# A change to a kernel

A Trainium2 kernel in Tile. Each change is traced through the code before it is run; then its result is given, and at the end why.

## The inputs

From the reference program:

~~~python
D_MODEL = 1024
BATCH = 1
SEQ = 512
DEPTH = 2
N_A = DEPTH // 2
N_B = DEPTH - N_A
CONV_WIDTH = 31
N_HEADS = 8
HEAD_DIM = 64
V_DIM = 2 * HEAD_DIM
QK_WIDTH = 2 * N_HEADS * HEAD_DIM
V_WIDTH = N_HEADS * V_DIM
N_BUCKETS = 32
MAX_DISTANCE = 128
Q_BLOCK = 128
N_EXPERTS = 16
N_GROUPS = 4
EXPERTS_PER_GROUP = N_EXPERTS // N_GROUPS
TOP_K = 2
D_EXPERT = 512
ALPHA = (2.0 * DEPTH) ** 0.25
BETA = (8.0 * DEPTH) ** -0.25
LN_EPS = 1e-5
kernel_name = "yoco_conformer_diffattn_grouped_moe"
_drawn_inputs = setup_inputs
def setup_inputs(seed: int = 0) -> dict:
    key = jax.random.key(seed)
    ks = jax.random.split(key, 32)
    nrm = jax.random.normal
    D, f32 = D_MODEL, jnp.float32
    w_kv_k = nrm(ks[9], (D, QK_WIDTH), f32) * D ** -0.5
    w_kv_v = nrm(ks[10], (D, V_WIDTH), f32) * D ** -0.5 * BETA
    return {
        "x": nrm(ks[0], (BATCH, SEQ, D), f32),
        "a_w_pw1": nrm(ks[1], (N_A, D, 2 * D), f32) * D ** -0.5,
        "a_b_pw1": 0.02 * nrm(ks[2], (N_A, 2 * D), f32),
        "a_w_dw": nrm(ks[3], (N_A, CONV_WIDTH, D), f32) * CONV_WIDTH ** -0.5,
        "a_b_dw": 0.02 * nrm(ks[4], (N_A, D), f32),
        "a_ln_g": 1.0 + 0.02 * nrm(ks[5], (N_A, D), f32),
        "a_ln_b": 0.02 * nrm(ks[6], (N_A, D), f32),
        "a_w_pw2": nrm(ks[7], (N_A, D, D), f32) * D ** -0.5 * BETA,
        "a_b_pw2": 0.02 * nrm(ks[8], (N_A, D), f32),
        "w_kv": jnp.concatenate([w_kv_k, w_kv_v], axis=1),
        "b_w_q": nrm(ks[11], (N_B, D, QK_WIDTH), f32) * D ** -0.5,
        "b_lambda": 0.1 * nrm(ks[12], (N_B, 4, HEAD_DIM), f32),
        "b_subln_g": 1.0 + 0.02 * nrm(ks[13], (N_B, V_DIM), f32),
        "b_w_o": nrm(ks[14], (N_B, V_WIDTH, D), f32) * V_WIDTH ** -0.5 * BETA,
        "rel_bias": 0.5 * nrm(ks[15], (N_BUCKETS, N_HEADS), f32),
        "ln_mix_g": 1.0 + 0.02 * nrm(ks[16], (DEPTH, D), f32),
        "ln_mix_b": 0.02 * nrm(ks[17], (DEPTH, D), f32),
        "ln_ffn_g": 1.0 + 0.02 * nrm(ks[18], (DEPTH, D), f32),
        "ln_ffn_b": 0.02 * nrm(ks[19], (DEPTH, D), f32),
        "router_w": nrm(ks[20], (D, N_EXPERTS), f32) * D ** -0.5,
        "router_bias": 0.01 * nrm(ks[21], (N_EXPERTS,), f32),
        "moe_w_gate": nrm(ks[22], (DEPTH, N_EXPERTS, D, D_EXPERT), f32) * D ** -0.5,
        "moe_w_up": nrm(ks[23], (DEPTH, N_EXPERTS, D, D_EXPERT), f32) * D ** -0.5,
        "moe_w_down": nrm(ks[24], (DEPTH, N_EXPERTS, D_EXPERT, D), f32) * D_EXPERT ** -0.5 * BETA,
    }
def setup_inputs(seed=0):
    import zlib
    import numpy as np
    out = dict(_drawn_inputs(seed))
    spreads = {}
    factors = {'a_b_pw1': 3.638, 'b_subln_g': 4.482}
    for name, (base, spread) in spreads.items():
        noise = np.random.default_rng([zlib.crc32(name.encode()), seed]).standard_normal(out[name].shape)
        drawn = base * np.exp(spread * noise) if base else spread * noise
        out[name] = __import__('jax').numpy.asarray(drawn.astype(out[name].dtype))
    for name, factor in factors.items():
        out[name] = (out[name] * factor).astype(out[name].dtype)
    return out
~~~

## The kernel

This version passes the check below. Parts that the changes do not touch are left out, as marked.

~~~python
import itertools
import math
from contextlib import ExitStack
import numpy as np
import concourse.bass as bass
import concourse.tile as tile
from concourse import mybir
from concourse._compat import with_exitstack
F32 = mybir.dt.float32
F32R = mybir.dt.float32r
F16 = mybir.dt.float16
I32 = mybir.dt.int32
AF = mybir.ActivationFunctionType
ALU = mybir.AluOpType
ET = mybir.EngineType
AX = mybir.AxisListType
PSUM = bass.MemoryType.PSUM
DRAM = bass.MemoryType.DRAM
P = 128
D = 1024
T = 512
NT = T // P
KC = D // P
TAPS = 31
HEADS = 8
E = 16
NG = 4
F = 512
EPS = 1e-5
ALPHA = 4.0 ** 0.25
# ... lines 31 to 37 stand in the diff
SEGS = {0: "G31", 1: "V31", 2: "V31", 3: "G31", 4: "V31", 5: "V31", 6: "P20 V11", 7: "P16 G6 V9"}
SEG_ORDER = (0, 1, 2, 3, 4, 5, 6, 7)
# ... lines 40 to 44 left out
W2_SLOT = (2, 3, 0, 1)
W2_LOW = "VVVVGGGG"
# ... lines 47 to 56 stand in the diff
    p = np.arange(P)
    c[:, C_ID:C_ID + P] = np.eye(P)
    c[:, C_TRI:C_TRI + P] = (p[:, None] < p[None, :])
    c[:, C_IOTA:C_IOTA + P] = p[None, :] + 1
    c[:, C_TID:C_TID + NT] = p[:, None] + P * np.arange(NT)[None, :]
# ... lines 62 to 69 stand in the diff
    large = 16 + (np.log(nf / 16) / math.log(8.0) * 16).astype(np.int32)
    bucket = np.where(n < 16, n, np.minimum(large, 31))
    oh = np.zeros((33, L_REL), np.float32)
# ... lines 73 to 79 left out
class Plan:
# ... lines 81 to 83 left out
    def add(self, eng, cost, fn, reads=(), writes=(), prio=0):
        i = len(self.todo)
        after = set()
        for k in reads:
            after.add(self.writer.get(k))
            self.readers.setdefault(k, set()).add(i)
        for k in writes:
            after.add(self.writer.get(k))
            after |= self.readers.pop(k, set())
            self.writer[k] = i
        after -= {None, i}
        self.todo.append((eng, cost, fn, after, (prio, i)))
    def run(self):
# ... lines 97 to 105 left out
        while ready:
            at, _, i = min((max(free.get(self.todo[i][0], 0.0), begin[i]), self.todo[i][4], i) for i in ready)
            ready.remove(i)
            eng, cost, fn, _, prio = self.todo[i]
# ... lines 110 to 121 left out
class Halves:
    def __init__(self, tiles):
        self.tiles = tiles
    def __getitem__(self, at):
        p, k, *rest = at
        if isinstance(k, slice):
            return self.tiles[k.start // 4][(p, slice(0, 4), *rest)]
        return self.tiles[k // 4][(p, k % 4, *rest)]
class Later:
    def __init__(self, get):
        self.get = get
# ... lines 133 to 136 left out
        self.buf, self.at = buf, 0
    def tile(self, shape):
        n = math.prod(shape[1:])
        v = self.buf[0:shape[0], self.at:self.at + n]
        self.at += n
        return v.rearrange("p (a b) -> p a b", b=shape[2]) if len(shape) == 3 else v
@with_exitstack
def trunk(ctx: ExitStack, tc, x, a_w_pw1, a_b_pw1, a_w_dw, a_b_dw, a_ln_g, a_ln_b, a_w_pw2, a_b_pw2,
# ... lines 145 to 148 left out
    V, A, G, S, PE = nc.vector, nc.scalar, nc.gpsimd, nc.sync, nc.tensor
    uid = [0]
    def nm(s):
        uid[0] += 1
        return f"{s}_{uid[0]}"
    cp = ctx.enter_context(tc.tile_pool(name="cp", bufs=1))
    ring = ctx.enter_context(tc.tile_pool(name="ring", bufs=1, reuse_waits="tile"))
    wide = ctx.enter_context(tc.tile_pool(name="wide", bufs=1, reuse_waits="tile"))
    pst = ExitStack()
    psum = {}
    def psum_plan(**tags):
        pst.close()
        p = pst.enter_context(tc.tile_pool(name=nm("ps"), bufs=1, space=PSUM, reuse_waits="tile"))
# ... lines 162 to 167 left out
        return p.tile(shape, F32, tag=tag, name=nm(tag), bufs=n)
    def bank(shape):
        return pbank("mm", shape)
    def tbank(shape):
        return pbank("tp", shape)
    psum_plan(all=8)
    nxt, under_way = {}, []
    home, far = (ring, "raw", RAW), (wide, "c", 4)
    ways = [[home]]
    def load(src, shape, queue=None):
# ... lines 178 to 181 left out
        raw = pool.tile(shape, F32, tag=tag, name=nm("raw"), bufs=n)
        to = [(raw[:, i], part) for i, part in enumerate(src)] if isinstance(src, (list, tuple)) else [(raw, src)]
        ins = [queue.dma_start(*t).ins for t in to]
        if len(under_way) >= IN_FLIGHT:
            for i in ins:
                tc.add_manual_dep(i, under_way[-IN_FLIGHT].name, mybir.DependencyInfo(
# ... lines 188 to 199 left out
    def slots(pool):
        out = []
        for t in ("hi", "lo"):
            near = [ring.tile([P, 1024], F32R, tag=t, name=nm(t), bufs=4) for _ in range(4)]
            far = [pool.tile([P, 2048], F32, tag="c", name=nm(t), bufs=4).bitcast(F32R) for _ in range(2)]
            out.append([near[0:2], near[2:4]] + [[f[:, 0:1024], f[:, 1024:2048]] for f in far])
        return out
    def piece(src, shape):
        return parts(load(src, shape))
# ... lines 209 to 211 left out
    def dense_pieces(w, c0, get=piece):
        v = w[:, c0:c0 + 512].rearrange("(h j p) c -> h p j c", h=2, p=P)
        return [get(v[h], [P, 4, 512]) for h in range(2)]
    def mm3(acc, sh, sl, mh, ml, first, last):
        PE.matmul(acc, sh, mh, start=first, stop=False)
        PE.matmul(acc, sh, ml, start=False, stop=False)
        return PE.matmul(acc, sl, mh, start=False, stop=last).ins
    xs = [dr.tile([T, D], F32, name=f"xs{i}") for i in range(2)]
    x1 = dr.tile([T, D], F32, name="x1")
    ys = [dr.tile([T, D], F32, name=f"ys{i}") for i in range(2)]
# ... lines 222 to 232 stand in the diff
    V.memset(ones, 1.0)
    zero = cp.tile([P, 1], F32, name="zero")
    V.memset(zero, 0.0)
# ... lines 236 to 244 stand in the diff
    def rstd_of(dst, var, n, scale=None, eps=EPS):
        t = cp.tile([P, 8], F32, tag="rs_t", name=nm("rs_t"), bufs=4)
        if scale is None:
# ... lines 248 to 269 left out
    def transpose_tokens(dsts, src, strided, get=tbank):
# ... lines 271 to 287 left out
    def negated_logits(l, dst, pl, mv, rs):
        _, gains, shifts = rterms[l]
        V.scalar_tensor_tensor(dst, gains, mv[:, 0:1], pl, op0=ALU.mult, op1=ALU.subtract)
        V.scalar_tensor_tensor(dst, dst, rs[:, 0:1], shifts, op0=ALU.mult, op1=ALU.subtract)
    def t4(name, shape, dt=F32):
        return cp.tile(shape, dt, tag=name, name=nm(name))
    def load_sigmoid(after):
        A.activation(cp.tile([P, 1], F32, tag="sgl", name=nm("sgl")), after, AF.Sigmoid)
# ... lines 296 to 300 left out
        aff, sel, o1, pos, msk, rank, gs, gr = (R[k] for k in ("aff", "sel", "o1", "pos", "msk", "rank", "gs", "gr"))
# ... lines 302 to 345 left out
        V.tensor_scalar(pad, ips, 0.0, 4096.0, op0=ALU.is_equal, op1=ALU.mult)
        V.scalar_tensor_tensor(ix, ips, -1.0, pad, op0=ALU.add, op1=ALU.add)
    def select_tasks(plan, b, R, z, zk, banks, late):
# ... lines 349 to 365 left out
        if k == NT - 1:
            ips = R["pc"][:, NT, E:E + 1]
            def find():
                for c in range(NT):
                    PE.matmul(ips, late["oh1"][:, c], tidp[:, c:c + 1], start=(c == 0), stop=(c == NT - 1))
# ... lines 371 to 377 left out
    def route_gates(R):
        g, m1 = R["o1"], t4("gm1", [P, NT, 1])
        V.tensor_tensor(g, R["aff"], R["msk"], op=ALU.mult)
        V.tensor_reduce(m1, g, axis=AX.X, op=ALU.add)
# ... lines 382 to 388 stand in the diff
            V.tensor_scalar(g, g, 4096.0, None, op0=ALU.mult)
            V.tensor_copy(gp[:, :, :, k], g)
        R["gp"] = gp
        cnt = R["cnt"]
        nb = t4("nb", [P, E])
        nb2 = t4("nb2", [P, E])
        V.tensor_scalar(nb, cnt, float(P), None, op0=ALU.is_gt)
# ... lines 396 to 406 stand in the diff
        with ExitStack() as st:
            mp = st.enter_context(tc.tile_pool(name=f"moe{l}", bufs=2, reuse_waits="tile"))
            under_way.clear()
            ways.append([*order[2:4], order[-1], *order[4:], *order[:2]])
            st.callback(ways.pop)
# ... lines 412 to 419 stand in the diff
                ix = mp.tile([P, 4], I32, tag="ix", name=nm("ix"), bufs=8)
                rows_of(ix[:, :n], pad[:, :n], ips)
                return ix
            def slot_gates(gps, n):
                sg = mp.tile([P, 4], F32, tag="sgate", name=nm("sgate"), bufs=8)
                t = mp.tile([P, 4], F32, tag="sgt", name=nm("sgt"))
                V.tensor_scalar(t[:, :n], gps[:, :, 2], 2.0 ** -24, None, op0=ALU.mult)
                V.scalar_tensor_tensor(t[:, :n], gps[:, :, 1], 2.0 ** -12, t[:, :n], op0=ALU.mult, op1=ALU.add)
# ... lines 428 to 437 stand in the diff
                return xg
            def transposed(xg):
                xh = mp.tile([P, KC, P], F32R, tag="xgh", name=nm("xgh"))
                xl = mp.tile([P, KC, P], F32R, tag="xgl", name=nm("xgl"))
                transpose_tokens(lambda h, pt: split(xh[:, 4 * h:4 * h + 4], xl[:, 4 * h:4 * h + 4], pt), xg, True)
                return xh, xl
            def halves_in(w, get=piece):
                if isinstance(w, list):
# ... lines 446 to 456 stand in the diff
                    if h and between:
                        between()
                    for j in range(4):
                        k = 4 * h + j
                        wh, wl = w[h][j // 2]
                        mm3(acc, xh[:, k], xl[:, k], wh[:, j % 2], wl[:, j % 2], k == 0, k == KC - 1)
                return acc
            def gated(w, xT, between=None):
                g = project(*xT, halves_in(w), between)
                sg = mp.tile([P, F], F32, tag="sg", name=nm("sg"), bufs=1)
                A.activation(sg, g, AF.Silu)
# ... lines 468 to 476 stand in the diff
                hv = hh.rearrange("t (p j) -> t j p", j=4)
                pt = tbank([P, 4, P])
                for j in range(4):
                    PE.transpose(pt[:, j], hv[:, j], ident)
                split(hT, hL, pt)
# ... lines 482 to 488 stand in the diff
                        wh, wl = wdp[h][j]
                        k = 2 * h + j
                        for n in range(2):
                            c = slice(n * 512, (n + 1) * 512)
# ... lines 493 to 499 left out
            rows, gate = {}, {}
            def find_rows(es, ohs):
                ips = tbank([P, len(es)])
                for k, e in enumerate(es):
                    if e not in ohs:
                        ohs[e] = onehot(R["pos"][:, :, e:e + 1])
                    for b in range(NT):
                        PE.matmul(ips[:, k:k + 1], ohs[e][:, b], tidp[:, b:b + 1], start=(b == 0), stop=(b == NT - 1))
# ... lines 508 to 529 stand in the diff
                V.tensor_tensor(pin, pre, nb, op=ALU.add)
                s1 = t("ovs1", [P, E])
                V.tensor_scalar(s1, pre, float(j), None, op0=ALU.is_le)
# ... lines 533 to 544 stand in the diff
                hot_b = hot[:, None, :].to_broadcast([P, NT, E])
                w3 = t("ovw3", [P, NT, E])
                pj = t("ovpj", [P, NT, 1])
                V.tensor_tensor(w3, R["pos"], hot_b, op=ALU.mult)
# ... lines 549 to 553 left out
                    V.tensor_tensor(w3, R["gp"][:, :, :, k], hot_b, op=ALU.mult)
                    V.tensor_reduce(gj32[:, :, k:k + 1], w3, axis=AX.X, op=ALU.add)
                V.tensor_copy(gj, gj32)
                oh = onehot(pj)
                ips = tbank([P, 1])
                gps = tbank([P, 1, 3])
                for b in range(NT):
                    PE.matmul(ips, oh[:, b], tidp[:, b:b + 1], start=(b == 0), stop=(b == NT - 1))
                for b in range(NT):
                    PE.matmul(gps[:, 0], oh[:, b], gj[:, b], start=(b == 0), stop=(b == NT - 1))
# ... lines 564 to 641 stand in the diff
        r = pool.tile([P, D], F32, tag="cr", name=nm("cr"), bufs=4)
        S.dma_start(r, ysrc[P * tb:P * (tb + 1)])
        layer_norm(r, g_bc, b_bc, EPS / ALPHA ** 2)
        return r
    def out_norm(l, st):
        p = st.enter_context(tc.tile_pool(name=f"on{l}", bufs=1, reuse_waits="tile"))
# ... lines 648 to 655 left out
    def rows_out(plan, l, b, z, zk, acc, turned, logit, rx, norm, last=False):
        add = plan.add
# ... lines 658 to 686 left out
        for n in range(2):
            zv = lambda n=n: z[:, zs[n]]
            if last and n == 0:
# ... lines 690 to 693 left out
                def rest(zv=zv, n=n):
# ... lines 695 to 705 left out
    def pick_room(plan, R, more, keys):
        def take():
            pool, tag, n = more[2]
            R["xT0"] = pool.tile([P, 2, KC, P], F32R, tag=tag, name=nm("xT0"), bufs=n)
        plan.add("NONE", 0, take, [], keys + ["xT0"])
    def first_parts(plan, pieces):
        for i in range(2):
            for u in range(4):
                def part(k, u=u, i=i):
                    if not u and not k:
                        raw_of[i], pieces[i] = pieces[i], []
                    if u % 2 == 0 and not k:
                        pieces[i].append([ring.tile([P, 2, 512], F32R, tag=t, name=nm(t), bufs=4) for t in ("hi", "lo")])
# ... lines 719 to 722 left out
                    return G.tensor_tensor(lo, src, hi.bitcast(F32), op=ALU.subtract)
                keys = [("hi", i, u // 2), ("lo", i, u // 2)]
                plan.add("ACT", .5, lambda part=part: part(0), [], [("raw", i), *keys], 3)
                plan.add("POOL", 1.25, lambda part=part: part(1), [], [("raw", i), keys[1]], 3)
# ... lines 727 to 736 stand in the diff
    wT = ma.tile([P, KC, 32], F32, name="wT")
    wTh = ma.tile([P, KC, 32], F32R, name="wTh")
    wTl = ma.tile([P, KC, 32], F32R, name="wTl")
    sig = ma.tile([P, T], F32, name="sig")
    hh = [ma.tile([P, T + TAPS - 1], F32R, name=nm("hh")) for _ in range(2)]
    hl = [ma.tile([P, T + TAPS - 1], F32R, name=nm("hl")) for _ in range(2)]
    prod = [ma.tile([P, T], F32, name=nm("prod")) for _ in range(3)]
    yb = [more0[1][0].tile([P, 4, T], F32, tag="b", name=nm("yconv"), bufs=2) for _ in range(2)]
    y = [yb[c // 4][:, c % 4] for c in range(KC)]
    raws = [ring.tile([P, 2048], F32, tag="raw", name=nm("raw"), bufs=RAW) for _ in range(4)]
# ... lines 747 to 751 left out
    sums = cp.tile([P, 4, E], F32, name="gsum")
# ... lines 753 to 762 left out
    add = plan.add
# ... lines 764 to 923 left out
    groups = iter([(his[i][u], los[i][u], ("hi", i, u), ("lo", i, u)) for i in range(2) for u in range(2)]
                  + [tuple(t.tiles[i // 2].rearrange("p k t -> p (k t)")[:, 1024 * (i % 2):1024 * (i % 2 + 1)] for t in (xh, xl))
                     + (("A", i), ("A", 4 + i)) for i in range(4)])
# ... lines 927 to 935 left out
        at, w = None, 0
# ... lines 937 to 1038 left out
    late = {"nr": cp.tile([P, 1], F32, name="nr0")}
    def change():
        ma_stack.close()
        mb = mb_stack.enter_context(tc.tile_pool(name="m0b", bufs=1, reuse_waits="tile"))
        more0[0] = (sm0.enter_context(raw_pool("right")), "a", 2)
        late.update(g=mb.tile([P, D], F32, name="g0"), b=mb.tile([P, D], F32, name="b0"))
        late.update({("rx", i): mb.tile([P, KC, P], F32, name=nm("rxT")) for i in range(2)})
        late["oh0"] = mb.tile([P, NT, P], F32, name=nm("oh0"))
        late["rel"] = mb.tile([33, HEADS], F32, name="rel")
        late["rh"] = mb.tile([P, 2, L_REL], F32, name="rh")
        late["oh1"] = late["rh"][:, 0, 0:256].bitcast(F16).rearrange("p (a b) -> p a b", b=P)
# ... lines 1050 to 1084 left out
    R = {}
# ... lines 1086 to 1091 left out
    for b in rx:
# ... lines 1093 to 1098 left out
        if b == 3:
            pick_room(plan, R, more0, [(t, c) for t in ("sh", "sl") for c in range(4)])
        if b >= 2:
            for c in {2: (0, 1, 2), 3: (3,)}[b]:
# ... lines 1103 to 1111 stand in the diff
        if m < 2:
            S.dma_start(raw, w.rearrange("(p j) f -> p j f", j=KC)[:, 4 * (i % 2):4 * (i % 2) + 4])
        else:
            S.dma_start(raw.rearrange("p a b -> p (a b)").rearrange("p (j d) -> p j d", j=2),
                        w.rearrange("(p j) d -> p j d", j=4)[:, 2 * (i % 2):2 * (i % 2) + 2])
        first0.append(raw)
# ... lines 1118 to 1144 stand in the diff
    sm0.close()
    spv, spk = raw_pool("right"), raw_pool("right")
    spv, spk = (sm1.enter_context(p) for p in (spv, spk))
# ... lines 1148 to 1151 left out
    obp = obs.enter_context(tc.tile_pool(name="m1v", bufs=1, side="right", reuse_waits="tile"))
    ob = [obp.tile([P, HEADS, P], F32, name=f"ob{i}") for i in rx]
    xp = xst.enter_context(tc.tile_pool(name="m1x", bufs=1, side="right", reuse_waits="tile"))
    xh = xp.tile([P, KC, T], F32R, name="xh1")
# ... lines 1156 to 1162 stand in the diff
    lg = cp.tile([P, NT, E], F32, tag="lg", name=nm("lg"))
    late = {"nr": cp.tile([P, 1], F32, name="nr1")}
    plan = Plan()
    add = plan.add
# ... lines 1167 to 1172 left out
    def qk_piece(name, j):
        def get(raw):
            dst = raw.rearrange("p (m k c) -> p m k c", m=2, k=KC)
            v = qk_w[name].rearrange("(k p) (m c) -> m p k c", p=P, m=2)
            for m in range(2):
                S.dma_start(dst[:, m], v[m][:, :, P * j:P * (j + 1)])
        return get
    pieces = [("V", 0, 0), ("V", 0, 1), ("K", 0), ("Q", 0), ("K", 1), ("Q", 1), ("V", 1, 0), ("V", 1, 1),
              ("K", 2), ("Q", 2), ("K", 3), ("Q", 3), ("O", 0, 0), ("O", 0, 1), ("O", 1, 0), ("O", 1, 1)]
    slot = {p: i % 4 for i, p in enumerate(pieces)}
    def weight_load(p):
        s = slot[p]
        get = {"V": lambda: out_piece(w_kv, D + 512 * p[1], p[2]), "O": lambda: out_piece(b_w_o[0], 512 * p[1], p[2]),
               "K": lambda: qk_piece("kT", p[1]), "Q": lambda: qk_piece("qT", p[1])}[p[0]]()
        add("SP", 2.91, lambda: get(flat(raws[s])), [], [("raw", s)])
    def weight_parts(p, low):
        s = slot[p]
        for u in range(2):
            v = slice(1024 * u, 1024 * (u + 1))
            split_tasks(plan, his[s][u], los[s][u], flat(raws[s])[:, v], 1024, ("hi", s, u), ("lo", s, u),
# ... lines 1193 to 1199 stand in the diff
        okeys = [("ob", b, j) for j in range(4)]
# ... lines 1201 to 1206 stand in the diff
        st = cp.tile([P, 2, 6], F32, tag="ln_st", name=nm("ln_st"), bufs=4)
        mv = cp.tile([P, 2], F32, tag="ln_mv", name=nm("ln_mv"), bufs=4)
# ... lines 1209 to 1245 left out
    def change():
        cst_.close()
        sb0.close()
        dp = sm1.enter_context(raw_pool())
        more1.append((dp, "d", 2))
        at = ats.enter_context(tc.tile_pool(name="m1a", bufs=1, reuse_waits="tile"))
        late["bias"], pp = (dp.tile([P, 4, 512], F32, tag="d", name=nm("d"), bufs=2) for _ in range(2))
        late["bias"] = late["bias"].rearrange("p a (b c) -> p (a b) c", c=2 * P)
        late["p"] = [[pp[:, 2 * m + i] for i in range(2)] for m in range(2)]
        late["aT"] = [at.tile([P, 4, P], F32, name=nm("aT")) for _ in range(2)]
        late["oh0"] = late["aT"][0]
        late["oh1"] = late["aT"][1].rearrange("p a b -> p (a b)")[:, 0:256].bitcast(F16).rearrange("p (a b) -> p a b", b=P)
        late["junk"] = [at.tile([P, P], F32, name=nm("junk")) for _ in range(2)]
# ... lines 1259 to 1278 left out
        for i, (name, sc) in enumerate((("K", 1.0), ("Q", 0.125))):
# ... lines 1280 to 1299 left out
        nb = min(nk, 2 * P)
# ... lines 1301 to 1303 left out
        sc = [bk[s0 + m] for m in range(2)]
# ... lines 1305 to 1354 left out
    def attend(j, rows=tuple(reversed(rx))):
# ... lines 1356 to 1381 left out
    def change_x():
        xst.close()
        ot = xst.enter_context(tc.tile_pool(name="m1o", bufs=1, side="right", reuse_waits="tile"))
        late["oh"] = [ot.tile([P, KC, P], F32R, name=nm("oTh")) for _ in range(2)]
        late["ol"] = [ot.tile([P, KC, P], F32R, name=nm("oTl")) for _ in range(2)]
        late.update(g=ot.tile([P, D], F32, name="g1"), b=ot.tile([P, D], F32, name="b1"))
# ... lines 1388 to 1436 left out
    R = {}
# ... lines 1438 to 1440 left out
        select_tasks(plan, b, R, Later(lambda b=b: zt(b)), ("z", b), [(v4(bk[n]), ("bk", n)) for n in range(2)], late)
    first1 = []
    def first_load(i):
        pool, tag, n = order1()[i % 13]
        raw = pool.tile([P, 4, F], F32, tag=tag, name=nm("raw"), bufs=n)
        m, e = FIRST[i // 2]
        w = (moe_w_gate, moe_w_up, moe_w_down)[m][1, e]
        if m < 2:
            S.dma_start(raw, w.rearrange("(p j) f -> p j f", j=KC)[:, 4 * (i % 2):4 * (i % 2) + 4])
        else:
            S.dma_start(raw.rearrange("p a b -> p (a b)").rearrange("p (j d) -> p j d", j=2),
                        w.rearrange("(p j) d -> p j d", j=4)[:, 2 * (i % 2):2 * (i % 2) + 2])
        first1.append(raw)
    def order1():
        return [more1[0], more1[1], home, home, home, home, more1[1], more1[0]] + [far] * 4 + [more1[2]]
    where = [[("vv", 0, b) for b in rx], [("kq", 0, a, m) for a in range(2) for m in range(2)]] \
# ... lines 1457 to 1464 left out
    with tc.manual_schedule(engines={ET.PE, ET.DVE, ET.Activation, ET.Pool, ET.SP}):
# ... lines 1466 to 1476 left out
    add = plan.add
    cb = sb1.enter_context(tc.tile_pool(name="cmb1", bufs=1, reuse_waits="tile"))
    rows = [cb.tile([P, D], F32, name=f"cr{b}") for b in rx]
# ... lines 1480 to 1506 left out
    with tc.manual_schedule(engines={ET.PE, ET.DVE, ET.Activation, ET.Pool, ET.SP}):
# ... lines 1508 to 1515 left out
def kernel(**inputs):
# ... lines 1517 to 1520 left out
    cst, relhot = shape_constants()
    for name in _INS + ["cst", "relhot"]:
        a = np.ascontiguousarray({"cst": cst, "relhot": relhot}[name] if name in ("cst", "relhot") else inputs[name])
        arrays[f"in_{name}"] = a
        args.append(nc.dram_tensor(f"in_{name}", a.shape, mybir.dt.from_np(a.dtype), kind="ExternalInput").ap())
    args.append(nc.dram_tensor("out", (1, T, D), F32, kind="ExternalOutput").ap())
# ... lines 1527 to 1530 left out
~~~

## The check

Each version is built for the chip and then run in the instruction-level simulator with its race detector on. The run must end, and the outputs must be finite and agree with the reference within bounds. A version can fail by a data race, a semaphore race, a deadlock, NaN or inf, wrong values, a read of memory that it has not written, or a refusal by the build. The simulator fills memory that was never written with NaN and refuses most reads of bytes that still belong to an earlier tile. Tile gives a tile its slot at its first write; tiles of one tag take their slots in the order in which the code first writes them, while other ready work may be reordered; a deadlock over slots is found when the kernel is built.

## Change 1, to the kernel above

~~~diff
--- before.py
+++ after.py
@@ -31,7 +31,7 @@
 LAM0 = 0.8 - 0.6 * math.exp(-0.3 * 1)
 BIG = 1.0e30
 MAX_EXTRA = 7
-FIRST = ((0, 0), (1, 0), (0, 1), (2, 0), (1, 1), (0, 2), (2, 1), (1, 2))
+FIRST = ((0, 0), (1, 0), (0, 1), (2, 0), (1, 1), (0, 2), (2, 1), (1, 2), (0, 3))
 RAW = 4
 W_LOW = "VV" * 16
 XL_LOW = "VVVVVVVV"
@@ -47,10 +47,12 @@
 LN_LOW = "GGGGGGGG"
 PRI = dict(x=0, w1=1, diag=1, prod=2, add=3, turn=3, w2=4, bp2=5, gw=5, conv=5, tiny=1, hh=1)
 LN_PARTS = ((0, 1, 2), (3, 4), (5, 6), (7,))
-IN_FLIGHT = 2
+MID = 8
+Y_BUFS = 1
+IN_FLIGHT = 3
 LAST = ("GG", "VV", "GG", "VV", "VG", "VV", "VV", "VV")
-C_ID, C_TRI, C_IOTA, C_TID, C_TIE, C_EXP, C_T16 = 0, 128, 256, 384, 388, 404, 420
-C_W = 676
+C_ID, C_TRI, C_IOTA, C_TID, C_TIE, C_EXP = 0, 128, 256, 384, 388, 404
+C_W = 420
 L_REL = 384
 def shape_constants():
     c = np.zeros((P, C_W), np.float32)
@@ -62,8 +64,6 @@
     q = np.arange(4)
     c[:, C_TIE:C_TIE + 16] = np.where(q[None, :] < q[:, None], -2.0 ** -126, 0.0).reshape(1, -1)
     c[:, C_EXP:C_EXP + E] = np.arange(E)[None, :]
-    e = np.arange(E)
-    c[:, C_T16:C_T16 + E * E] = (e[None, :] < e[:, None]).astype(np.float32).reshape(1, -1)
     rel = 255 - np.arange(L_REL)
     n = np.maximum(rel, 0)
     nf = np.maximum(n, 1).astype(np.float32)
@@ -222,11 +222,11 @@
     brel = dr.tile([HEADS, P, L_REL], F32, name="brel")
     ident = cp.tile([P, P], F32, name="ident")
     A.dma_start(ident, cst[:, C_ID:C_ID + P])
-    cs = cp.tile([P, C_W - P], F32, name="cs")
-    G.dma_start(cs, cst[:, P:C_W])
-    tid = cs[:, C_TID - P:C_TID - P + NT]
-    tie4 = cs[:, C_TIE - P:C_TIE - P + 16].rearrange("p (a b) -> p a b", a=4)
-    eidx = cs[:, C_EXP - P:C_EXP - P + E]
+    cs = cp.tile([P, C_W - C_TID], F32, name="cs")
+    G.dma_start(cs, cst[:, C_TID:C_W])
+    tid = cs[:, 0:NT]
+    tie4 = cs[:, C_TIE - C_TID:C_TIE - C_TID + 16].rearrange("p (a b) -> p a b", a=4)
+    eidx = cs[:, C_EXP - C_TID:C_EXP - C_TID + E]
     mhalf = cp.tile([P, 8], F32, name="mhalf")
     V.memset(mhalf, -0.5)
     ones = cp.tile([P, P], F32, name="ones")
@@ -236,9 +236,12 @@
     ones16 = cp.tile([P, P], F16, name="ones16")
     V.memset(ones16, 1.0)
     tri16 = cp.tile([P, P], F16, name="tri16")
-    V.tensor_copy(tri16, cs[:, C_TRI - P:C_TRI - P + P])
     iota1 = cp.tile([P, P], F16, name="iota1")
-    V.tensor_copy(iota1, cs[:, C_IOTA - P:C_IOTA - P + P])
+    with tc.tile_pool(name="wide0", bufs=1, reuse_waits="tile") as ip:
+        c0 = ip.tile([P, 2 * P], F32, name="c0")
+        G.dma_start(c0, cst[:, C_TRI:C_TRI + 2 * P])
+        V.tensor_copy(tri16, c0[:, 0:P])
+        V.tensor_copy(iota1, c0[:, P:2 * P])
     tidp = cp.tile([P, NT], F16, name="tidp")
     V.tensor_scalar(tidp, tid, 1.0, None, op0=ALU.add)
     rb = cp.tile([P, E], F32, name="rb")
@@ -382,7 +385,8 @@
         V.reciprocal(m1, m1)
         V.tensor_scalar(m1, m1, 1.0 / ALPHA, None, op0=ALU.mult)
         V.tensor_tensor(g, g, m1.to_broadcast([P, NT, E]), op=ALU.mult)
-        gp = t4("gp", [P, NT, E, 3], F16)
+        gp = t4("gp", [P, NT, E, 4], F16)
+        V.tensor_copy(gp[:, :, :, 3], tidp[:, :, None].to_broadcast([P, NT, E]))
         V.tensor_copy(gp[:, :, :, 0], g)
         for k in (1, 2):
             V.tensor_tensor(g, g, gp[:, :, :, k - 1], op=ALU.subtract)
@@ -396,11 +400,51 @@
         for k in (2, 3):
             V.tensor_scalar(nb2, cnt, float(k * P), None, op0=ALU.is_gt)
             V.tensor_tensor(nb, nb, nb2, op=ALU.add)
-        nx = t4("nx", [P, 1])
-        V.tensor_reduce(nx, nb, axis=AX.X, op=ALU.add)
-        nxi = t4("nxi", [P, 1], I32)
+        R["nb"] = nb
+    def bring_forward(R, pool):
+        def t(name, shape, dt=F32):
+            return pool.tile(shape, dt, tag=name, name=nm(name), bufs=1)
+        nb, n = R["nb"], E - MID
+        over, sc, hot, h1, stay, pi = (t(k, [P, E]) for k in ("bfo", "bfs", "bfh", "bf1", "bfn", "bfp"))
+        mx, has, at = t("bfx", [P, 1]), t("bfa", [P, 1]), slice(MID, MID + 1)
+        V.tensor_scalar(sc, eidx, MID - .5, None, op0=ALU.is_gt)
+        V.scalar_tensor_tensor(over, nb, 0.0, sc, op0=ALU.is_gt, op1=ALU.mult)
+        V.tensor_scalar(sc, eidx, -1.0, float(E), op0=ALU.mult, op1=ALU.add)
+        V.tensor_tensor(sc, sc, over, op=ALU.mult)
+        V.tensor_reduce(mx, sc, axis=AX.X, op=ALU.max)
+        V.scalar_tensor_tensor(hot, sc, mx[:, 0:1], over, op0=ALU.is_equal, op1=ALU.mult)
+        V.tensor_scalar(has, mx, 0.0, None, op0=ALU.is_gt)
+        V.tensor_copy(h1, hot)
+        V.scalar_tensor_tensor(h1[:, at], hot[:, at], 1.0, has, op0=ALU.add, op1=ALU.subtract)
+        V.tensor_scalar(stay, hot, -1.0, 1.0, op0=ALU.mult, op1=ALU.add)
+        def change(a, k, tag):
+            rest = list(a.shape[3:])
+            full = [P, k, n] + rest
+            m = lambda v: (v[:, None, MID:E, None] if rest else v[:, None, MID:E]).to_broadcast(full)
+            old, new = t(tag + "o", [P, k, 1] + rest, a.dtype), t(tag + "n", [P, k, 1] + rest)
+            prod = pool.tile([P, NT, P], F16, tag="oh", name=nm("prod"), bufs=3).rearrange("p a b -> p (a b)")
+            prod = prod.bitcast(F32)[:, 0:math.prod(full[1:])]
+            prod = prod.rearrange("p (b e k) -> p b e k", b=k, e=n) if rest else prod.rearrange("p (b e) -> p b e", b=k)
+            G.tensor_copy(old, a[:, :, at])
+            G.tensor_tensor(prod, a[:, :, MID:E], m(h1), op=ALU.mult)
+            if rest:
+                V.tensor_reduce(new[:, :, 0], prod.rearrange("p b e k -> p b k e"), axis=AX.X, op=ALU.add)
+            else:
+                V.tensor_reduce(new, prod, axis=AX.X, op=ALU.add)
+            G.tensor_tensor(prod, old.to_broadcast(full), m(hot), op=ALU.mult)
+            G.tensor_tensor(a[:, :, MID:E], a[:, :, MID:E], m(stay), op=ALU.mult)
+            G.tensor_tensor(a[:, :, MID:E], a[:, :, MID:E], prod, op=ALU.add)
+            G.tensor_copy(a[:, :, at], new)
+        V.tensor_copy(pi, eidx)
+        for a, k, tag in ((pi[:, None], 1, "bfi"), (nb[:, None], 1, "bfb"), (R["pos"], NT, "bfq"), (R["gp"], NT, "bfg")):
+            change(a, k, tag)
+        V.tensor_tensor(nb[:, at], nb[:, at], has, op=ALU.subtract)
+        nx, nxi, pii = t("bfr", [P, 2]), t4("nxi", [P, 2], I32), t4("pii", [P, E], I32)
+        V.tensor_reduce(nx[:, 0:1], nb, axis=AX.X, op=ALU.add)
+        V.tensor_copy(nx[:, 1:2], has)
         V.tensor_copy(nxi, nx)
-        R["nb"], R["nxi"] = nb, nxi
+        V.tensor_copy(pii, pi)
+        R.update(nxi=nxi, pi=pi, pii=pii, has=has)
     def raw_pool(side=None):
         return tc.tile_pool(name=nm("raw"), bufs=1, reuse_waits="tile", **({"side": side} if side else {}))
     def moe(l, R, xsrc, ydst, more, order, pre, ahead):
@@ -412,8 +456,8 @@
             xg_bufs = {}
             def onehot(pcol):
                 oh = mp.tile([P, NT, P], F16, tag="oh", name=nm("oh"), bufs=3)
-                V.tensor_tensor(oh, iota1[:, None, :].to_broadcast([P, NT, P]),
-                                pcol.to_broadcast([P, NT, P]), op=ALU.is_equal)
+                nxt["hot"] = V.tensor_tensor(oh, iota1[:, None, :].to_broadcast([P, NT, P]),
+                                             pcol.to_broadcast([P, NT, P]), op=ALU.is_equal).ins
                 return oh
             def slot_rows(ips, n):
                 pad = mp.tile([P, 4], F32, tag="pad", name=nm("pad"))
@@ -428,10 +472,10 @@
                 V.tensor_tensor(sg[:, :n], t[:, :n], gps[:, :, 0], op=ALU.add)
                 return sg
             def gather(ixcol, i):
-                if i % 3 not in xg_bufs:
-                    xg_bufs[i % 3] = mp.tile([P, D], F32, name=f"xg{i}_{l}", bufs=1)
-                    G.memset(xg_bufs[i % 3], 0.0)
-                xg = xg_bufs[i % 3]
+                if i % 2 not in xg_bufs:
+                    xg_bufs[i % 2] = mp.tile([P, D], F32, name=f"xg{i}_{l}", bufs=1)
+                    G.memset(xg_bufs[i % 2], 0.0)
+                xg = xg_bufs[i % 2]
                 G.indirect_dma_start(out=xg, out_offset=None, in_=xsrc[:, :],
                                      in_offset=bass.IndirectOffsetOnAxis(ap=ixcol, axis=0),
                                      bounds_check=T - 1, oob_is_err=False)
@@ -446,11 +490,11 @@
                     return [r if isinstance(r, list) else parts(r) for r in w]
                 v = w.rearrange("(p j) f -> p j f", j=KC)
                 return [get(v[:, 4 * h:4 * h + 4], [P, 4, F]) for h in range(2)]
-            def halves_out(w):
+            def halves_out(w, get=piece):
                 if isinstance(w, list):
                     return [parts(r.rearrange("p a b -> p (a b)").rearrange("p (j d) -> p j d", j=2)) for r in w]
                 v = w.rearrange("(p j) d -> p j d", j=4)
-                return [piece(v[:, 2 * h:2 * h + 2], [P, 2, D]) for h in range(2)]
+                return [get(v[:, 2 * h:2 * h + 2], [P, 2, D]) for h in range(2)]
             def project(xh, xl, w, between=None):
                 acc = bank([P, F])
                 for h in range(2):
@@ -468,9 +512,8 @@
                 return sg
             def product(w, xT, sg):
                 u = project(*xT, halves_in(w))
-                hh = mp.tile([P, F], F32, tag="hh", name=nm("hh"), bufs=1)
-                V.tensor_tensor(hh, sg, u, op=ALU.mult)
-                return hh
+                V.tensor_tensor(sg, sg, u, op=ALU.mult)
+                return sg
             def turned(hh):
                 hT = mp.tile([P, 4, P], F32R, tag="hTh", name=nm("hTh"), bufs=1)
                 hL = mp.tile([P, 4, P], F32R, tag="hTl", name=nm("hTl"), bufs=1)
@@ -482,7 +525,7 @@
                 return hT, hL
             def expert_out(wd, hT, hL, ixcol, gcol):
                 wdp = halves_out(wd)
-                y = mp.tile([P, D], F32, tag="y", name=nm("y"), bufs=3)
+                y = mp.tile([P, D], F32, tag="y", name=nm("y"), bufs=Y_BUFS)
                 accs = [bank([P, 512]) for _ in range(2)]
                 for h in range(2):
                     for j in range(2):
@@ -508,22 +551,26 @@
                 t = slot_rows(ips, len(es))
                 for k, e in enumerate(es):
                     rows[e] = t[:, k:k + 1]
-            def find_gates(es, ohs):
-                gps = tbank([P, len(es), 3])
+            def find(es, ohs):
+                fps = tbank([P, len(es), 4])
                 for k, e in enumerate(es):
                     for b in range(NT):
-                        PE.matmul(gps[:, k], ohs[e][:, b], R["gp"][:, b, e], start=(b == 0), stop=(b == NT - 1))
-                t = slot_gates(gps, len(es))
+                        PE.matmul(fps[:, k], ohs[e][:, b], R["gp"][:, b, MID if e == "mid" else e], start=(b == 0),
+                                  stop=(b == NT - 1))
+                t, ix = slot_gates(fps, len(es)), slot_rows(fps[:, :, 3], len(es))
                 for k, e in enumerate(es):
                     gate[e] = t[:, k:k + 1]
+                    rows.setdefault(e, ix[:, k:k + 1])
             xT, ohs = {}, {}
             def extra_block(j):
                 def t(name, shape, dt=F32):
                     return mp.tile(shape, dt, tag=name, name=nm(name), bufs=1)
                 nb = R["nb"]
-                pre3 = t("pre3", [P, E, E])
-                V.tensor_tensor(pre3, cs[:, C_T16 - P:C_T16 - P + E * E].rearrange("p (a b) -> p a b", a=E),
-                                nb[:, None, :].to_broadcast([P, E, E]), op=ALU.mult)
+                pre3 = mp.tile([P, NT, P], F16, tag="oh", name=nm("pre3"), bufs=3)
+                pre3 = pre3.rearrange("p a b -> p (a b)").bitcast(F32).rearrange("p (a b) -> p a b", a=E)
+                V.tensor_tensor(pre3, eidx[:, None, :].to_broadcast([P, E, E]),
+                                eidx[:, :, None].to_broadcast([P, E, E]), op=ALU.is_lt)
+                V.tensor_tensor(pre3, pre3, nb[:, None, :].to_broadcast([P, E, E]), op=ALU.mult)
                 pre = t("pre", [P, E])
                 V.tensor_reduce(pre, pre3, axis=AX.X, op=ALU.add)
                 pin = t("pin", [P, E])
@@ -533,12 +580,14 @@
                 hot = t("ovhot", [P, E])
                 V.scalar_tensor_tensor(hot, pin, float(j), s1, op0=ALU.is_gt, op1=ALU.mult)
                 ev = t("ovev", [P, 1])
-                V.tensor_tensor(s1, hot, eidx, op=ALU.mult)
+                V.tensor_tensor(s1, hot, R["pi"], op=ALU.mult)
                 V.tensor_reduce(ev, s1, axis=AX.X, op=ALU.add)
                 ei = t("ovei", [P, 1], I32)
                 V.tensor_copy(ei, ev)
                 er = nc.values_load(ei[0:1, 0:1], engines=(ET.SP,), min_val=0, max_val=E - 1)
                 V.tensor_scalar(s1, pre, -float(P), float(P * (j + 1)), op0=ALU.mult, op1=ALU.add)
+                V.scalar_tensor_tensor(s1[:, MID:MID + 1], R["has"], float(P), s1[:, MID:MID + 1], op0=ALU.mult,
+                                       op1=ALU.add)
                 V.tensor_tensor(s1, s1, hot, op=ALU.mult)
                 off = t("ovoff", [P, 1])
                 V.tensor_reduce(off, s1, axis=AX.X, op=ALU.add)
@@ -564,78 +613,85 @@
                 ix = slot_rows(ips, 1)
                 sg = slot_gates(gps, 1)
                 xg = gather(ix[:, 0:1], E + j)
-                return dict(er=er, ix=ix, sg=sg, xg=xg)
+                return dict(er=er, ix=ix[:, 0:1], sg=sg[:, 0:1], xg=xg)
             def weights_of(er):
                 return [w[l, bass.ds(er, 1)].rearrange("o a b -> (o a) b") for w in (moe_w_gate, moe_w_up, moe_w_down)]
-            def run_extra(j, blk):
+            def run_block(blk, w):
+                xt_ = transposed(blk["xg"])
+                expert_out(w[2], *turned(product(w[1], xt_, gated(w[0], xt_))), blk["ix"], blk["sg"])
+            def run_extra(j):
                 with tc.If(n_ovf > j):
-                    if blk is None:
-                        blk = extra_block(j)
-                        blk["w"] = weights_of(blk["er"])
-                    wg, wu, wd = blk["w"]
-                    xt_ = transposed(blk["xg"])
-                    expert_out(wd, *turned(product(wu, xt_, gated(wg, xt_))), blk["ix"][:, 0:1], blk["sg"][:, 0:1])
+                    blk = extra_block(j)
+                    run_block(blk, weights_of(blk["er"]))
                     if j + 1 < MAX_EXTRA:
-                        run_extra(j + 1, None)
-            def weight(w, e):
-                if not pre:
+                        run_extra(j + 1)
+            at, kept = {}, []
+            def weight(k, e):
+                w = (moe_w_gate, moe_w_up, moe_w_down)[k]
+                if pre:
+                    return [pre.pop(0), pre.pop(0) if pre else
+                            load(w[l, e].rearrange("(p j) f -> p j f", j=KC)[:, 4:8], [P, 4, F])]
+                if e < MID:
                     return w[l, e]
-                return [pre.pop(0), pre.pop(0) if pre else
-                        load(w[l, e].rearrange("(p j) f -> p j f", j=KC)[:, 4:8], [P, 4, F])]
-            groups = {1: [4, 5, 6, 7], 3: [8, 9, 10, 11], 7: [12, 13, 14, 15]}
-            first, sg, sums = None, {}, []
+                if e not in at:
+                    at[e] = nc.values_load(R["pii"][0:1, e:e + 1], engines=(ET.SP,), min_val=0, max_val=E - 1)
+                v = weights_of(at[e])[k]
+                if e > MID:
+                    return v
+                kept.append((halves_out if k == 2 else halves_in)(v, load))
+                return kept[-1]
+            groups = {1: [1, 4, 5], 2: [6, 7], 3: [8, 9], 5: [10, 11], MID - 1: [12, 13, "mid"], 9: [14, 15]}
+            sg, sums = {}, []
             xT[0], rows[1] = (R["xT0"][:, 0], R["xT0"][:, 1]), R["ix1"]
-            ahd = [gather(rows[1], 1)]
+            ahd = {1: gather(rows[1], 1)}
             for e in (0, 2, 3):
                 ohs[e] = onehot(R["pos"][:, :, e:e + 1])
-            sg[0] = gated(weight(moe_w_gate, 0), xT[0])
+            sg[0] = gated(weight(0, 0), xT[0])
+            find_rows([0, 2, 3], ohs)
             for e in range(E):
-                if e in groups:
-                    find_rows(groups[e], ohs)
-                    find_gates(groups[e], ohs)
-                if e == 1:
-                    ahd.append(gather(rows[4], 4))
                 if e + 1 < E:
-                    xT[e + 1] = transposed(ahd.pop(0))
-                if e and e + 4 < E:
-                    ahd.append(gather(rows[e + 4], e + 4))
+                    xT[e + 1] = transposed(ahd[e + 1])
+                for i in range(e + 2, min(e + 4, E)):
+                    if e == MID and i == e + 3:
+                        ahd["mid"] = gather(rows["mid"], i)
+                    elif i in rows and i not in ahd:
+                        ahd[i] = gather(rows[i], i)
                 turned_x = nxt["low"]
-                if e == 0:
-                    find_rows([0, 2, 3], ohs)
-                    ahd += [gather(rows[i], i) for i in (2, 3)]
-                hh, hT = product(weight(moe_w_up, e), xT[e], sg[e]), []
+                with tc.issue_after(nxt["hot"]) if e == 0 else ExitStack():
+                    hh, hT = product(weight(1, e), xT[e], sg[e]), []
+                for i in groups.get(e, ()):
+                    if i == "mid":
+                        beyond = mp.tile([P, NT, 1], F32, tag="mid", name=nm("mid"), bufs=1)
+                        V.tensor_scalar(beyond, R["pos"][:, :, MID:MID + 1], -float(P), None, op0=ALU.add)
+                        ohs[i] = onehot(beyond)
+                    else:
+                        ohs[i] = onehot(R["pos"][:, :, i:i + 1])
                 if e + 1 < E:
-                    sg[e + 1] = gated(weight(moe_w_gate, e + 1), xT[e + 1], lambda: hT.append(turned(hh)))
+                    sg[e + 1] = gated(weight(0, e + 1), xT[e + 1], lambda: hT.append(turned(hh)))
                 else:
                     hT.append(turned(hh))
                 if e == 0:
                     with tc.issue_after(turned_x):
                         route_gates(R)
-                        ohs[1] = onehot(R["pos"][:, :, 1:2])
-                        find_gates([0, 1, 2, 3], ohs)
-                if e == E - 3:
+                        find([0, 2, 3], ohs)
+                if e in groups:
+                    find(groups[e], ohs)
+                if e == 2:
                     with tc.issue_after(turned_x):
-                        first = extra_block(0)
-                sums.append(expert_out(weight(moe_w_down, e), *hT[0], rows[e], gate[e]))
-            under_way.clear()
+                        bring_forward(R, mp)
+                sums.append(expert_out(weight(2, e), *hT[0], rows[e], gate[e]))
+                if e == MID:
+                    under_way.clear()
+                    n_mid = nc.values_load(R["nxi"][0:1, 1:2], min_val=0, max_val=1)
+                    with tc.If(n_mid > 0):
+                        run_block(dict(ix=rows["mid"], sg=gate["mid"], xg=ahd["mid"]), kept)
             n_ovf = nc.values_load(R["nxi"][0:1, 0:1], min_val=0, max_val=MAX_EXTRA)
             ways.append([home])
-            first["w"] = weights_of(first["er"])
-            n = 1 if ahead else 2
-            for i, get in enumerate(ahead):
-                if i:
-                    with tc.issue_after(sums[E - 1 - len(ahead) + i]):
-                        get(lambda *a: load(*a, A))
-                else:
-                    with tc.issue_after(nxt["load"]):
-                        get(load)
             with tc.issue_after(nxt["load"]):
-                if n == 1:
-                    ways[-1] = more[:1]
-                for i in range(n):
-                    first["w"][i] = halves_in(first["w"][i], load)
-            ways[-1] = more[2 - n:]
-            run_extra(0, first)
+                for get in ahead:
+                    get(load)
+            ways[-1] = list(more)
+            run_extra(0)
             ways.pop()
             return sums[-1]
     def combine(pool, ysrc, tb, g_bc, b_bc):
@@ -727,10 +783,10 @@
     raw_of = {}
     sb0, sb1, sm0, sm1 = ExitStack(), ExitStack(), ExitStack(), ExitStack()
     m0_stack, ma_stack, mb_stack = ExitStack(), ExitStack(), ExitStack()
-    more0 = [None, (sm0.enter_context(raw_pool("right")), "b", 2), (sm0.enter_context(raw_pool("right")), "d", 2)]
+    more0 = [None, (sm0.enter_context(raw_pool("right")), "b", 2), (sm0.enter_context(raw_pool("right")), "d", 4)]
     m0 = m0_stack.enter_context(tc.tile_pool(name="m0", bufs=1, reuse_waits="tile"))
-    xh = Halves([more0[2][0].tile([P, 4, T], F32R, tag="d", name=nm("xh"), bufs=2) for _ in range(2)])
-    xl = Halves([m0.tile([P, 4, T], F32R, name=nm("xl")) for _ in range(2)])
+    xl, xh = (Halves([more0[2][0].tile([P, 4, T], F32R, tag="d", name=nm(s), bufs=4) for _ in range(2)])
+              for s in ("xl", "xh"))
     xt = [m0.tile([P, D], F32, name=f"xt{b}") for b in range(NT)]
     ma = ma_stack.enter_context(tc.tile_pool(name="m0a", bufs=1, reuse_waits="tile"))
     h = ma.tile([P, KC, T + TAPS - 1], F32, name="hglu")
@@ -1103,9 +1159,9 @@
                 select_tasks(plan, c, R, xt[c], ("xt", c), [(v4(bk[n]), ("bk", n)) for n in range(2)], late)
     first0 = []
     def order0():
-        return [home] * RAW + [more0[0]] * 2 + [more0[1]] * 2 + [far] * 4 + [more0[2]]
+        return [home] * RAW + [more0[0]] * 2 + [more0[1]] * 2 + [far] * 4 + [more0[2]] * 3
     def first_load(i):
-        pool, tag, n = order0()[i % 13]
+        pool, tag, n = order0()[i % 15]
         raw = pool.tile([P, 4, F], F32, tag=tag, name=nm("raw"), bufs=n)
         m, e = FIRST[i // 2]
         w = (moe_w_gate, moe_w_up, moe_w_down)[m][0, e]
@@ -1118,27 +1174,22 @@
     far_keys = [[(t, s, u) for u in range(2)] for t in ("hi", "lo") for s in (2, 3)]
     where = [[("raw", s)] for s in range(4)] + [[("a", i)] for i in range(2)] \
         + [[("y", c) for c in range(4 * i, 4 * i + 4)] for i in range(2)] + far_keys \
-        + [[(t, c) for t in ("sh", "sl") for c in range(4 * i, 4 * i + 4)] for i in range(2)]
-    where.pop(12)
-    for i in range(15):
-        if i == 13:
+        + [[(t, c) for t in ("sh", "sl") for c in range(4 * i, 4 * i + 4)] for i in (1, 0, 1)]
+    for i in range(17):
+        if i == 15:
             first_parts(plan, first0)
-        add("SP", 2.91, lambda i=i: first_load(i), ["late"] * (i >= 4) + ["xT0"] * (i == 12), where[i % 13] + ["order"], 0)
+        add("SP", 2.91, lambda i=i: first_load(i), ["late"] * (i >= 4) + ["xT0"] * (12 <= i < 15),
+            where[i % 15] + ["order"], 0)
     with tc.manual_schedule(engines={ET.PE, ET.DVE, ET.Activation, ET.Pool, ET.SP}):
         plan.run()
     psum_plan(mm=6, tp=2)
     mb_stack.close()
     m0_stack.close()
-    def qk_pieces(w, j, get=piece):
-        v = w.rearrange("(k p) (m c) -> m p k c", p=P, m=2)
-        return get([v[m][:, :, P * j:P * (j + 1)] for m in range(2)], [P, 2, KC, P])
     qk_w = dict(kT=w_kv[:, 0:D], qT=b_w_q[0])
     ahead0 = []
     for hf in range(2):
         ahead0.append(lambda get, hf=hf: nxt.setdefault("wv", []).append(
             get(w_kv[:, D:D + 512].rearrange("(h j p) c -> h p j c", h=2, p=P)[hf], [P, 4, 512])))
-    for name in ("kT", "qT"):
-        ahead0.append(lambda get, name=name: nxt.update({name: qk_pieces(qk_w[name], 0, get)}))
     moe(0, R, xs[0], ys[0], more0, order0(), first0, ahead0)
     op = sb0.enter_context(tc.tile_pool(name="on0", bufs=1, reuse_waits="tile"))
     gf, bf = (op.tile([P, D], F32, name=nm("gbf")) for _ in range(2))
@@ -1156,7 +1207,7 @@
     xl = xp.tile([P, KC, T], F32R, name="xl1")
     cb = cst_.enter_context(tc.tile_pool(name="cmb0", bufs=1, reuse_waits="tile"))
     xa = [cb.tile([P, KC, P], F32, name=nm("xa")) for _ in range(2)]
-    raws = [*nxt["wv"], nxt["kT"], nxt["qT"]]
+    raws = nxt["wv"] + [ring.tile([P, 2048], F32, tag="raw", name=nm("raw"), bufs=RAW) for _ in range(2)]
     his, los = slots(wide)
     psum_plan(all=8)
     bk = [pbank("all", [P, 512]) for _ in range(8)]
@@ -1193,7 +1244,7 @@
                         [("raw", s)], low[u], 3)
     def w_keys(p, u):
         return [(t, slot[p], u) for t in ("hi", "lo")]
-    for i, p in enumerate(pieces[:4]):
+    for i, p in enumerate(pieces[:2]):
         weight_parts(p, W_LOW[2 * i:2 * i + 2])
     for b in rx:
         r = ob[b].rearrange("p a b -> p (a b)")
@@ -1201,6 +1252,9 @@
         add("SP", 1.46, lambda b=b, r=r: S.dma_start(r, ys[0][P * b:P * (b + 1)]), [], okeys)
     for k, (t, v) in enumerate(((gf, ln_ffn_g), (bf, ln_ffn_b))):
         add("SP", 1.46, lambda t=t, v=v: S.dma_start(t, v[0][None, :].to_broadcast([P, D])), [], ["gb" + str(k)])
+    for i in (2, 3):
+        weight_load(pieces[i])
+        weight_parts(pieces[i], W_LOW[2 * i:2 * i + 2])
     for b in rx:
         r = ob[b].rearrange("p a b -> p (a b)")
         okeys = [("ob", b, j) for j in range(4)]
~~~

### Trace

1. The hunks, in order.
 - Constants: `FIRST` gains (0, 3), `MID = 8`, `Y_BUFS = 1`, `IN_FLIGHT = 3`, and `C_T16` leaves. `cs` shrinks to columns from `C_TID`.
 - `tri16` and `iota1` come from a temporary `c0`.
 - `gp` grows to 4 columns, the fourth holding `tidp`.
 - `bring_forward` swaps one overflowing expert into position 8 of `pi`, `nb`, `pos` and `gp`.
 - `onehot` stores `nxt["hot"]`. `gather` uses two `xg` buffers. `halves_out` takes `get`.
 - `product` writes in place into `sg`, so tag `hh` goes. `y` has 1 buffer.
 - `find` merges rows and gates. `pre3` uses tag `oh`. `run_block` is new.
 - The expert loop is regrouped, with a `tc.If(n_mid > 0)` at `e == MID`.
 - Tag `d` of `more0[2]` gets 4 buffers, `order0` has 15 entries, and 17 first loads are made. `ahead0` loses K and Q, which layer 1 now loads through its plan.

2. Constants. `cs` has 420 - 384 = 36 columns: tid 0..3, tie4 4..19, eidx 20..35. `c0` reads columns 128..383, where C_TRI = 128 and C_IOTA = 256 lie. `V.tensor_copy(tri16, c0[:, 0:P])` and the iota copy follow the DMA by dependency. No reader of the removed T16 columns is left, since `pre3` is now built as `eidx[b] < eidx[a]`, the same triangle. These agree.

3. `pre3` in tag `oh`: [P, 4, 128] F16 is 1024 B, which is 256 F32 = 16 x 16. The `prod` of `bring_forward` needs at most 4 * 8 * 4 = 128 F32, also inside 256. The three `oh` slots hold 0, 2, 3 before the loop, and `find([0, 2, 3], ohs)` at e = 0 ends their use before `[1, 4, 5]` at e = 1. At e = 2, `find([6, 7])` precedes `bring_forward`. The tag has room at each trip.

4. Is the swap arithmetic right? With overflow at expert 11 only, `sc` = 16 - 11 = 5, `mx` = 5, `hot` = one at 11, `has` = 1, `h1[8]` = 0 + 1 - 1 = 0. `new` is column 11, `prod` puts the old column 8 at 11, and column 8 then gets `new`. With no overflow, `mx` = 0, `over` makes `hot` zero, `h1[8]` = 1, and `new` is column 8 itself. With 8 overflowing, `hot[8]` = 1 and `h1[8]` = 1. `nb[8]` loses `has`, and the extra block adds `has * P` to its offset at MID. The operands are in SBUF, legal for GpSimd, and the reductions run on VectorE along the free dimension.

5. Do rows exist before each gather? Before the loop, rows 0, 2, 3 are found and `rows[1]` is `ix1`. e = 0 gathers 2 and 3; e = 2 gathers 4 and 5 (found at e = 1); e = 3 gathers 6; e = 4 gathers 7; e = 5 gathers 8 (found at e = 3); e = 6 gathers 9; e = 7 gathers 10 (found at e = 5). At e = 8, `range(10, 12)` meets i = 11 and gathers `rows["mid"]` into buffer 1, whose row 9 was just transposed. e = 9 gathers 11 and 12, and e = 11 gathers 14, found at e = 9. Every `transposed(ahd[e + 1])` finds its key, and two buffers are enough.

6. Weights of the mid block. `kept` receives gate at e = 7 (`weight(0, 8)`), then up and down at e = 8. For `weight(0, 9)`, e > MID, so nothing is added. The order gate, up, down is what `run_block(..., kept)` takes. From g8 to d8 there are 8 raw loads (g8, u8, g9, d8, two each). Layer 0's `ways` list has 2 + 1 + 11 + 2 = 16 entries, so none of the kept raws is reused before the If. Layer 1 has 14 entries, also above 8.

7. `product` in place at an ordinary trip. `V.tensor_tensor(sg, sg, u, op=ALU.mult)` returns `sg`. The next `gated` calls `between()` inside `project`, so `turned(hh)` traces the transposes that read the old `sg` before `A.activation(sg, g, AF.Silu)` writes the next tile. With `bufs=1` the old tile's last reader precedes the new first write. The ordinary trips are sound.

8. Which tiles are live at the If of e = 8? The printed order is: `product(weight(1, 8), ..., sg[8])`; then `sg[e + 1] = gated(weight(0, e + 1), ...)`, which writes `sg[9]`; then `expert_out(weight(2, 8), ...)`; then `with tc.If(n_mid > 0): run_block(...)`. Inside, `run_block` calls `gated(w[0], xt_)`, which again does `mp.tile([P, F], F32, tag="sg", ..., bufs=1)` and writes it with the activation. The tag has one slot, and it holds `sg[9]`. The last accesses of `sg[9]` are the multiply in `product(weight(1, 9), xT[9], sg[9])` and the transposes of `turned` at e = 9, both after the If in the code.

9. Could the e = 9 accesses be scheduled ahead of the If and free the slot? An If is scheduled as one unit. `product` at e = 9 needs `parts` of the up weights, tags `hi` and `lo`. The If's block also makes first writes in those tags through `parts(r)` on the kept raws, and these come earlier in the code. First writes of one tag keep code order, so the e = 9 parts wait for those inside the If, and the If waits for the `sg` slot that only e = 9 releases. That is a closed cycle. It does not depend on whether `n_mid` is 1, because the block is built either way.

10. Is there another `sg` buffer or an early release? The line with `bufs=1` is printed unchanged in `gated`, `return sg` follows the activation, and only the separate `hh` tag was removed. The old code met its If blocks only after the loop, when no `sg` was pending; `run_extra(0)` still does. Nothing copies `sg[9]` elsewhere before the If.

11. Other live tiles at that point. `xgh`/`xgl` have 2 slots: `xT[9]` keeps one, and the mid block takes the one of `xT[8]`, already consumed. `y` with one slot is free after `expert_out(8)` completes, and `hTh` likewise. PSUM tags `mm` and `tp` hold nothing across the If. Only `sg` is stuck.

12. Remaining places. Layer 0's first loads are 17 over 15 slots: items 15 and 16 return to home raws, after `first_parts` takes the raws of items 0 and 1. Layer 1's `raws` takes two from `nxt["wv"]` and two fresh tiles, and `weight_load` for pieces 2 and 3 precedes their `weight_parts`. Tag `d` adds two 8 KiB slots, while `xl` leaves `m0`, and `y`, `xg`, `hh`, `cs` and `pre3` shrink; the full space total cannot be formed from the printed lines.

13. Weighing. The swap, rows, gathers and kept weights hold. The single `sg` slot, with `sg[9]` pending across the conditional block that needs a new `sg`, gives a wait cycle on every schedule, in layer 0 already, and slot deadlocks are found when the kernel is built. A space refusal is only a remote alternative. The forecast is a deadlock.

Verdict before the run: it deadlocks (chance of passing: 7 in 100).

### Result

The version deadlocked.

~~~text
DeadlockException: Deadlock detected!
Tile raw_641_4071 (needed by I-4072, InstDMACopy from kernel.py::184) is waiting for a slot of tag 'd' of pool 'raw_3' (bufs=4); all of that tag's slots are held by raw_474_3358, raw_512_3509, raw_624_4000, raw_629_4010.
Tile sg_563_3743 (needed by I-3685, BassTileConditionalBlock from kernel.py::686) is waiting for a slot of tag 'sg' of pool 'moe0' (bufs=1); all of that tag's slots are held by sg_536_3617.
If the tiles on a line above must be live at the same time, raise bufs= for their tag or give some of them another tag.
  line 1581, in kernel: with tile.TileContext(nc) as tc:
~~~

## Trying a fix

Steps 8 and 9 found it: `sg_563`, wanted by conditional block I-3685, waits for pool `moe0`'s one `sg` slot, held by `sg_536`, which is `sg[9]`. The `raw_641` line is likely secondary: a 16-load cycle back lies `raw_474`, apparently a kept weight. A repair must give `run_block` a slot free there; tag `y` is.

~~~diff
--- before.py
+++ after.py
@@ -506,7 +506,7 @@
                         mm3(acc, xh[:, k], xl[:, k], wh[:, j % 2], wl[:, j % 2], k == 0, k == KC - 1)
                 return acc
-            def gated(w, xT, between=None):
+            def gated(w, xT, between=None, tag="sg"):
                 g = project(*xT, halves_in(w), between)
-                sg = mp.tile([P, F], F32, tag="sg", name=nm("sg"), bufs=1)
+                sg = mp.tile([P, F], F32, tag=tag, name=nm("sg"), bufs=1)
                 A.activation(sg, g, AF.Silu)
                 return sg
@@ -619,5 +619,5 @@
             def run_block(blk, w):
                 xt_ = transposed(blk["xg"])
-                expert_out(w[2], *turned(product(w[1], xt_, gated(w[0], xt_))), blk["ix"], blk["sg"])
+                expert_out(w[2], *turned(product(w[1], xt_, gated(w[0], xt_, tag="y"))), blk["ix"], blk["sg"])
             def run_extra(j):
                 with tc.If(n_ovf > j):
~~~

At the If, the `y` tile of expert 8 depends only on earlier code. The block's product takes that slot, is last read by the transposes of `turned`, and only then does `expert_out` write its own `y`. The 2 KiB product fits the 4 KiB slot, so space is unchanged. A second `sg` buffer would add 2 KiB to a total that looks tight. The chief risk is a later deadlock, space refusal or wrong value that this one hid. Chance of passing: 77 in 100.

The patched version passed the check.

The pass confirms that the slot cycle was the fault, and that the `raw_641` line was not a separate blocker once the block could run. The patch cures it by asking for no `sg` slot in the block. In return the block's SiLU, in `run_extra` too, is now ordered after the release of the previous `y`. That a second `sg` buffer would not fit was not tested, and the patched version was not run on a chip.

## Why change 1 failed

The rule, given with the check, is that tiles of one tag are first written in code order; by step 9, an If is scheduled as one unit. The printed `project` shows that this closes the cycle: at e = 9 the multiply that reads `sg[9]` needs `u`, whose `acc = bank([P, F])` is a tile of tag `mm`. The If writes tiles of that tag too, earlier in the code, so the first write of this `acc` waits for the If. In the original kernel one `sg` slot was safe because `run_extra` ran only after the loop.

On a chip. The build stops while the instructions are being ordered, so no program exists and nothing reaches a chip.

The trace in hindsight. The forecast was right. Steps 8 to 10 decided it, with the right tile and holder.

Step 6 is false in "From g8 to d8 there are 8 raw loads (g8, u8, g9, d8, two each)": d7 is loaded between g8 and u8, so there are 10. Its conclusion stands, since 10 is below 14 and 16.

Step 9 rested on the left-out body of `parts` for its `hi` and `lo` link; the `mm` tiles of the printed `project` close the same cycle without it. The space total that step 12 left open is settled by the pass: the patched version, which adds no slot, fits.

To carry over. When a conditional block is moved into a software-pipelined loop, take each tag that the block writes and count its tiles that are written before the block and still have readers in it or after it. Unless such readers can be scheduled ahead of the block, the tag needs enough slots beyond those tiles for the block's own tiles; with one slot, a single such tile is then already too many.
